# A change to a kernel

A Trainium2 kernel in Tile. Each change is traced through the code before it is run; then its result is given, and at the end why.

## The inputs

From the reference program:

~~~python
D_MODEL = 1024
BATCH = 1
SEQ = 1024
DEPTH = 1
ATT_HEADS = 16
ATT_KV_HEADS = 2
ATT_HEAD_DIM = 64
ATT_WIDTH = ATT_HEADS * ATT_HEAD_DIM
KV_WIDTH = ATT_KV_HEADS * ATT_HEAD_DIM
WINDOW = 128
ATT_BLOCK = 128
REL_BUCKETS = 32
REL_MAX_DIST = 128
SG_GROUPS = 8
SG_CHUNK = 128
SG_WIDTH = 1024
SG_GROUP_DIM = SG_WIDTH // SG_GROUPS
SSM_WIDTH = 2 * D_MODEL
SSM_HEAD_DIM = 64
SSM_HEADS = SSM_WIDTH // SSM_HEAD_DIM
SSM_GROUPS = 4
SSM_STATE = 128
SSM_CONV = 4
SSM_CHUNK = 128
SSM_CONV_DIM = SSM_WIDTH + 2 * SSM_GROUPS * SSM_STATE
N_BRANCHES = 3
IN_SIZES = (ATT_WIDTH, KV_WIDTH, KV_WIDTH, ATT_WIDTH,
            SG_WIDTH, SG_WIDTH, SG_WIDTH,
            SSM_WIDTH, SSM_CONV_DIM, SSM_HEADS,
            N_BRANCHES * D_MODEL)
IN_COLS = sum(IN_SIZES)
EPS = 1e-6
kernel_name = "hybrid_swa_sgu_ssd_gated_merge"
_first_inputs = setup_inputs
_narrow_inputs = setup_inputs
~~~

The reference program's inputs, by name, type and shape:

~~~text
x: float32 [1, 1024, 1024]
w_in: float32 [1, 1024, 13600]
norm_pre: float32 [1, 1024]
norm_post: float32 [1, 1024]
rel_bias: float32 [32, 16]
att_sinks: float32 [1, 16]
sg_ln_g: float32 [1, 1024]
sg_ln_b: float32 [1, 1024]
sg_w: float32 [1, 8, 128, 128]
sg_b: float32 [1, 8, 128]
ssm_conv_w: float32 [1, 4, 3072]
ssm_conv_b: float32 [1, 3072]
ssm_dt_bias: float32 [1, 32]
ssm_a_log: float32 [1, 32]
ssm_d: float32 [1, 32]
ssm_norm_g: float32 [1, 2048]
w_br_att: float32 [1, 1024, 1024]
w_br_sg: float32 [1, 1024, 1024]
w_br_ssm: float32 [1, 2048, 1024]
w_out: float32 [1, 1024, 1024]
~~~

## The kernel

This version passes the check below. Parts that the changes do not touch are left out, as marked.

~~~python
import math
from contextlib import ExitStack
import numpy as np
import concourse.bass as bass
import concourse.tile as tile
from concourse import mybir
from concourse.masks import make_identity
from concourse._compat import with_exitstack
F32 = mybir.dt.float32
F32R = mybir.dt.float32r
AF = mybir.ActivationFunctionType
ALU = mybir.AluOpType
AX = mybir.AxisListType
PSUM = bass.MemoryType.PSUM
DRAM = bass.MemoryType.DRAM
P = 128
S = 1024
D = 1024
NB = S // P
# ... lines 20 to 22 left out
NGATE = 2
NPY = 2
OFF = {}
_o = 0
for _n, _w in (("q", 1024), ("k", 128), ("v", 128), ("za", 1024), ("u", 1024), ("vs", 1024),
               ("zs", 1024), ("zm", 2048), ("x", 2048), ("B", 512), ("C", 512), ("dt", 32),
# ... lines 29 to 32 left out
def hybrid_kernel(ctx, tc, t, out):
    nc = tc.nc
    V, A, G, T = nc.vector, nc.scalar, nc.gpsimd, nc.tensor
    ctx.enter_context(tc.manual_schedule(engines={mybir.EngineType.PE}))
    const = ctx.enter_context(tc.tile_pool(name="const", bufs=1))
    dram = ctx.enter_context(tc.tile_pool(name="dram", bufs=1, space=DRAM))
# ... lines 39 to 45 stand in the diff
    make_identity(nc, ident)
    mhalf_row = const.tile([P, 64], F32, name="mhalf_row")
    mhalf = mhalf_row[:, 0:1]
    V.memset(mhalf, -0.5)
    V.memset(mhalf_row[:, 1:2], 1.0)
    one = mhalf_row[:, 1:2]
    dsk, ng, bcv = mhalf_row[:, 2:18], mhalf_row[:, 18:34], mhalf_row[:, 34:58]
    bst = const.tile([P, NB, 4, 8], F32, name="bst")
    ssum = const.tile([P, 32], F32, name="ssum")
    acs, etot, dth, edec = (const.tile([P, NB, 32], F32, name=nm) for nm in ("acs", "etot", "dth", "edec"))
    y_dr = dram.tile([32, P, S], F32, name="y_dr")
    gate_dr = dram.tile([24, P, S], F32, name="gate_dr")
    acs_dr = dram.tile([2 * P, P], F32, name="acs_dr")
    v_dr = dram.tile([P, NB, P], F32, name="v_dr")
    vs_dr = dram.tile([P, NB, D], F32, name="vs_dr")
# ... lines 61 to 66 stand in the diff
        V.tensor_scalar(dst, src, scale, EPS, op0=ALU.mult, op1=ALU.add)
        G.tensor_tensor(dst, dst, mhalf, op=ALU.pow)
    def load_w(src, pool=wp, bufs=3, eng=V):
        n = src.shape[-1]
        raw = pool.tile([P, n], F32, name="raw", tag="raw", bufs=bufs)
        nc.sync.dma_start(out=raw, in_=src)
        hi = pool.tile([P, n], F32R, name="whi", tag="whi", bufs=bufs)
        lo = pool.tile([P, n], F32R, name="wlo", tag="wlo", bufs=bufs)
        A.copy(hi, raw)
        eng.tensor_tensor(lo, raw, hi.bitcast(F32), op=ALU.subtract)
        return hi, lo
    def ct_unit(src, rhs, evac, cuts=(KT,)):
        def run(ws):
            whi, wlo = ws[0]
            acc = {}
            for k1, half in [(k1, half) for k1 in cuts for half in range(2)]:
                k0 = ([0] + list(cuts))[list(cuts).index(k1)]
                if k0 == 0:
                    acc[half] = psum(ps_mm, "mm")
                ps = acc[half]
                for kt in range(k0, k1):
                    ks = slice(kt * P, (kt + 1) * P)
                    T.matmul(ps, lhsT=whi[:, ks], rhs=rhs(0, kt, half), start=kt == 0, stop=False)
                    T.matmul(ps, lhsT=whi[:, ks], rhs=rhs(1, kt, half), start=False, stop=False)
                    T.matmul(ps, lhsT=wlo[:, ks], rhs=rhs(0, kt, half), start=False, stop=kt == KT - 1)
                if k1 == KT:
                    evac(half, ps)
                yield 5.2 * (k1 - k0) / KT
        return [src], run
    def tc_unit(srcs, lhs, evac, n, mid=None, lead=False):
        def run(ws):
            per = KT // len(ws)
            acc = {}
            plan = [(tt, 0, KT) for tt in range(NB)]
            if lead:
                plan = [(tt, 0, KT - 1) for tt in range(3)] + [(tt, KT - 1, KT) for tt in range(3)] + plan[3:]
            for tt, k0, k1 in plan:
                if k0 == 0:
                    acc[tt] = psum(ps_mm, "mm")
                o = acc[tt][:, :n]
                for kt in range(k0, k1):
                    if mid is not None and kt == KT // 2:
                        mid(tt)
                    whi, wlo = ws[kt // per]
                    ks = slice((kt % per) * n, (kt % per) * n + n)
                    T.matmul(o, lhsT=lhs(0, kt, tt), rhs=whi[:, ks], start=kt == 0, stop=False)
                    T.matmul(o, lhsT=lhs(1, kt, tt), rhs=whi[:, ks], start=False, stop=False)
                    T.matmul(o, lhsT=lhs(0, kt, tt), rhs=wlo[:, ks], start=False, stop=kt == KT - 1)
                if k1 == KT:
                    evac(tt, o)
                yield 2.6 * (k1 - k0) / KT
        return srcs, run
    class Stream:
        def __init__(self):
            self.units, self.loaded, self.cur, self.debt = [], None, None, 0.0
        def add(self, *units):
            self.units.extend(units)
        def _load(self):
            srcs, run = self.units.pop(0)
            return run([load_w(s) for s in srcs])
        def _step(self):
            while True:
                if self.cur is None:
                    if self.loaded is None:
                        if not self.units:
                            return None
                        self.loaded = self._load()
                    self.cur, self.loaded = self.loaded, None
                if self.loaded is None and self.units:
                    self.loaded = self._load()
                c = next(self.cur, None)
                if c is not None:
                    return c
                self.cur = None
        def fill(self, us):
            self.debt += us
            while self.debt > 1.3:
                c = self._step()
                if c is None:
# ... lines 146 to 148 left out
        def drain(self):
            while self._step() is not None:
                pass
            self.debt = 0.0
    st = Stream()
    class PairStream:
# ... lines 155 to 198 stand in the diff
                return None
# ... lines 200 to 212 stand in the diff
                T.matmul(o, lhsT=hi[:, ks], rhs=h0, start=kt == 0, stop=False)
# ... lines 214 to 220 stand in the diff
                if x is o:
                    eng.tensor_tensor(d, d, o, op=op)
                else:
                    eng.tensor_tensor(d, x, d, op=op)
                self.units[u][1](b, t[name])
            if i == 0:
                A.copy(tmp("s1"), o)
            elif i == 1:
                t["u2"] = self.pool.tile([P, 512], F32, name="tu", bufs=1)
                V.tensor_tensor(t["u2"], t["s1"][:, 4:], o, op=ALU.add)
            elif i == 2:
                A.copy(tmp("s5"), o)
                G.tensor_tensor(tmp("u4"), t["u2"], t["s5"][:, 4:], op=ALU.add)
            elif i == 3:
                V.tensor_tensor(tmp("u3"), t["u2"], o, op=ALU.add)
                block(22, G, "s5", t["u3"][:, 4:])
            elif i == 4:
                block(12, V, "u4", o)
            elif i == 5:
# ... lines 240 to 247 stand in the diff
                self._step()
    ph1 = ExitStack()
    edge = ph1.enter_context(tc.tile_pool(name="edge", bufs=1, side="right"))
    wcv = edge.tile([P, 120], F32, name="wcv")[:, 0:96].rearrange("p (t k) -> p t k", k=4)
    hp = ph1.enter_context(tc.tile_pool(name="hp", bufs=1, side="right"))
    hB = {(i, j): [hp.tile([P, 4, 512], F32R, name=f"h{i}{j}{part}") for part in range(2)]
# ... lines 254 to 258 left out
    vsp = tc.tile_pool(name="vsp", bufs=1)
    vsp_open = ExitStack()
    vsp = vsp_open.enter_context(vsp)
    def gate_unit(i):
        def evac(half, ps):
            for f in range(2):
                gt = vsp.tile([P, 256], F32, name="vst", bufs=3)
                A.activation(gt, ps[:, f * 256:(f + 1) * 256], AF.Tanh, scale=0.5)
                c0 = half * 512 + f * 256
                nc.sync.dma_start(out=gate_dr[i, :, c0:c0 + 256], in_=gt)
        return ct_unit(t["w_gate"][i], h_ct, evac)
    def vs_unit(qd):
        def evac(tt, o):
            vt = vsp.tile([P, 256], F32, name="vst", bufs=3)
            A.copy(vt, o)
            V.bn_stats(bst[:, tt, qd, 0:6], o)
            nc.sync.dma_start(out=vs_dr[:, tt, qd * 256:(qd + 1) * 256], in_=vt)
        return tc_unit([t["w_vs"][qd - 1][i] for i in range(2)], h_tc, evac, 256)
    def silu2(dst, ps):
        A.activation(dst, ps, AF.Tanh, scale=0.5)
        V.scalar_tensor_tensor(dst, dst, 1.0, ps, op0=ALU.add, op1=ALU.mult)
    if True:
        with tc.tile_pool(name="xp", bufs=1) as xp:
            gpre = xp.tile([P, D], F32, name="gpre")
            dtr = xp.tile([P, NB, 32], F32, name="dtr")
            dtb = xp.tile([P, 32], F32, name="dtb")
            alog = xp.tile([P, 32], F32, name="alog")
            def load_x(tt):
                xt = xp.tile([P, D], F32, name="xt", bufs=2)
                for i in range(1 if tt else 2):
                    f = slice(i * 512, (i + 1) * 512) if tt == 0 else slice(0, D)
                    nc.sync.dma_start(out=xt[:, f], in_=t["x"][tt * P:(tt + 1) * P, f])
                return xt
            def norm(tt, xt):
                sq = xp.tile([P, D], mybir.dt.bfloat16, name="sq", bufs=1)
                ss = xp.tile([P, 2], F32, name="ss", bufs=2)
# ... lines 295 to 305 left out
            def flip(tt, hh):
                for i in range(2):
# ... lines 308 to 311 left out
                    src = ps.rearrange("p (k s) -> p k s", k=4)
# ... lines 313 to 343 left out
            _, run = tc_unit(None, h_tc, first_evac, 416, mid=first_pre)
# ... lines 345 to 405 left out
    with ExitStack() as es:
        ac = es.enter_context(tc.tile_pool(name="ac", bufs=1, reuse_waits="tile"))
# ... lines 408 to 419 left out
        def q_unit(pr):
            def evac(half, ps):
                if half == 0:
                    qs[pr] = [ac.tile([P, S], F32R, name=f"q{i}", bufs=2) for i in range(2)]
                fs = slice(half * 512, (half + 1) * 512)
                for i in range(2):
                    r = slice(i * 64, (i + 1) * 64)
                    o = slice(64 - i * 64, 128 - i * 64)
                    q = qs[pr][i]
                    A.activation(q[r, fs], ps[r], AF.Copy, scale=0.125)
                    V.scalar_tensor_tensor(q[o, fs], ps[r], 0.125, q[r, fs].bitcast(F32),
                                           op0=ALU.mult, op1=ALU.subtract)
            return ct_unit(t["w_q"][pr], h_ct, evac)
        def za_unit(pr):
            def evac(half, ps):
                if half == 0:
                    za[pr] = ac.tile([P, S], F32, name="za", bufs=2)
                silu2(za[pr][:, half * 512:(half + 1) * 512], ps)
# ... lines 438 to 441 left out
        bias = ac.tile([P, 16, P], F32, name="bias")
# ... lines 443 to 447 left out
        G.affine_select(own, own, pattern=[[0, 2], [-1, P]], compare_op=ALU.is_ge, fill=0.0, base=0,
                        channel_multiplier=1)
# ... lines 450 to 512 left out
        def att_values(n):
# ... lines 514 to 516 left out
            po = psum(ps_ac, "ac")
            for bb in range(2):
                b = b0 + bb
                o = po[:, bb * 256:(bb + 1) * 256]
                ops = [(b, parts[0][0]), (b, parts[1][0])]
# ... lines 522 to 526 left out
            lo = ac.tile([64, 512], F32, name="lo", bufs=1)
# ... lines 528 to 538 left out
        for n in range(32 + 3):
            if n < 32:
                att_scores(n)
                if n % 4 == 0:
                    if n // 4 + 1 < 8:
                        st.add(q_unit(n // 4 + 1), za_unit(n // 4 + 1))
                    else:
                        st.add(*[vs_unit(qd) for qd in range(2, 4)], *[gate_unit(i) for i in range(NGATE)])
# ... lines 547 to 554 left out
    es7 = ExitStack()
    sop = es7.enter_context(tc.tile_pool(name="sop", bufs=1, side="right", reuse_waits="tile"))
    s2, s1, s4 = ([sop.tile([P, 4, 512], F32R, name=f"S{i}{part}") for part in range(2)] for i in (2, 1, 4))
    blocks = [hB[0, 0], s2, s1, hB[1, 0], s4, hB[1, 1], hB[0, 1]]
    def split(to, kt, src):
        hi, lo = (x[:, kt, :] for x in to)
        A.copy(hi, src)
        V.tensor_tensor(lo, src, hi.bitcast(F32), op=ALU.subtract)
    with tc.tile_pool(name="bp", bufs=1, reuse_waits="tile") as bp:
        made = []
        for kt in range(5):
            if kt < 4:
# ... lines 567 to 572 left out
                G.tensor_tensor(x1, r[1, 0], r[1, 1], op=ALU.add)
                G.tensor_tensor(x2, x1, r[0, 0], op=ALU.subtract)
                G.tensor_tensor(x3, r[0, 0], r[1, 0], op=ALU.subtract)
                G.tensor_tensor(x4, r[0, 1], x2, op=ALU.subtract)
                made.append((x1, x2, x3, x4))
            st.fill(10.4)
            if kt > 0:
                x1, x2, _, x4 = made[kt - 1]
                for to, x in ((s1, x1), (s2, x2), (s4, x4)):
                    split(to, kt - 1, x)
        st.drain()
        for kt in range(4):
            split(hB[1, 0], kt, made[kt][2])
    vsp_open.close()
# ... lines 587 to 592 stand in the diff
            d = d[:, 4:]
            A.activation(d, d, AF.Tanh, scale=0.5)
            i, half = NGATE + 2 * n + b % 10 - 1, b // 10 - 1
            nc.sync.dma_start(out=gate_dr[i, :, half * 512:(half + 1) * 512], in_=d)
        return [t["w_gp"][n][k] for k in range(2)], evac
    def chunks(dr, g, half, j):
        return dr[g, half * 4:(half + 1) * 4, :, j, :].rearrange("c p l -> p c l")
# ... lines 600 to 623 stand in the diff
                store(bc_dr, g, half, k, body)
        def evac(b, d):
            half, k = b // 10 - 1, b % 10 - 1
            if half == 1:
                held[k] = d
                return
# ... lines 630 to 780 stand in the diff
        nc.sync.dma_start(out=rs_dr, in_=rt)
    with ExitStack() as es:
        gp = es.enter_context(tc.tile_pool(name="gp", bufs=1, reuse_waits="tile"))
        lng = gp.tile([P, 8], F32, name="lng")
        lnb = gp.tile([P, 8], F32, name="lnb")
        mv = gp.tile([P, NB, 2], F32, name="mv")
        rsv = gp.tile([P, NB], F32, name="rsv")
        ones = gp.tile([P, P], F32, name="ones")
        V.memset(ones, 1.0)
        nc.sync.dma_start(out=lng, in_=t["ln_g"])
        nc.sync.dma_start(out=lnb, in_=t["ln_b"])
        for c in range(NB):
# ... lines 793 to 812 stand in the diff
            nc.sync.dma_start(out=vg, in_=vs_dr[:, :, gs])
            w = gp.tile([P, P], F32, name="sgw", bufs=2)
            nc.sync.dma_start(out=w, in_=t["sg_wT"][:, g, :])
            bb = gp.tile([P, P], F32, name="sgb", bufs=2)
            bcast_load(bb, t["sg_b"][gs])
# ... lines 818 to 826 stand in the diff
            for half in range(2):
                pm = psum(ps_ac, "ac")
                for j in range(4):
                    T.matmul(pm[:, j * P:(j + 1) * P], lhsT=vg[:, half * 4 + j, :], rhs=w, start=True, stop=True)
                yt = gp.tile([P, 4, P], F32, name="yts", bufs=2)
# ... lines 832 to 852 stand in the diff
    def slot(n):
        if n in spare:
            return spare.pop(n)
        k = n % 12
        return [(py if k < NPY else pz).tile([P, S], F32R, name=f"y{i}", tag=f"y{i}_{k}") for i in range(2)]
    rsb = {}
    def load_y(n, eng=V):
        raw = (py if n % 4 < 2 else pz).tile([P, S], F32, name=f"yraw{n % 4 // 2}", bufs=2)
        nc.sync.dma_start(out=raw, in_=y_dr[n])
        if n < 16:
            if n % 4 == 0:
                rsb[0] = py.tile([P, S], F32, name="rsb", bufs=1)
                bcast_load(rsb[0], rs_dr[n // 4 * 8:n // 4 * 8 + 8, :].rearrange("c l -> (c l)"))
            G.tensor_tensor(raw, raw, rsb[0], op=ALU.mult)
        hi, lo = slot(n)
        A.copy(hi, raw)
        eng.tensor_tensor(lo, raw, hi.bitcast(F32), op=ALU.subtract)
        return hi, lo
    ys, pools, merged = {}, [], []
    def br_unit(un, dd):
        gi = (2, 2, 0, 1)[un]
        gt = {}
        def rhs(part, kt, half):
            return ys[un * 8 + kt][part][:, half * 512:(half + 1) * 512]
        def evac(half, ps):
            if half == 0:
                gt[0] = pools[0].tile([P, S], F32, name="gld", bufs=2)
                nc.sync.dma_start(out=gt[0], in_=gate_dr[gi * 8 + dd])
            fs = slice(half * 512, (half + 1) * 512)
            m = merged[dd][:, fs]
            if un == 0:
                V.scalar_tensor_tensor(m, gt[0][:, fs], 1.0, ps, op0=ALU.add, op1=ALU.mult)
            else:
                tm = pools[0].tile([P, 512], F32, name="tm", bufs=2)
                V.scalar_tensor_tensor(tm, gt[0][:, fs], 1.0, ps, op0=ALU.add, op1=ALU.mult)
                V.tensor_tensor(m, m, tm, op=ALU.add)
        return ct_unit(t["w_br"][un * 8 + dd], rhs, evac, (2, 4, 5, 6, 7, KT) if un == dd == 0 else (KT,))
# ... lines 890 to 893 left out
    st.loaded = st._load()
# ... lines 895 to 897 left out
    pz = ctx.enter_context(tc.tile_pool(name="pz", bufs=1, reuse_waits="tile"))
# ... lines 899 to 913 left out
    for kt in range(KT):
        hi, lo = slot(32 + kt)
        A.activation(hi, merged[kt], AF.Copy, scale=0.5)
        V.scalar_tensor_tensor(lo, merged[kt], 0.5, hi.bitcast(F32), op0=ALU.mult, op1=ALU.subtract)
# ... lines 918 to 923 left out
    def o_unit(qd):
        def evac(tt, o):
            cs = slice(qd * 256, (qd + 1) * 256)
            sq = pz.tile([P, 256], F32, name="sqo", bufs=1)
            A.activation(sq, o, AF.Square, accum_out=ssq[:, tt, qd:qd + 1])
            V.tensor_tensor(merged[tt][:, cs], o, gpost[:, cs], op=ALU.mult)
            if qd < 3:
                return
            xt = py.tile([P, D], F32, name="xt2", tag="yraw0", bufs=2)
            nc.sync.dma_start(out=xt, in_=t["x"][tt * P:(tt + 1) * P, :])
            rs = pz.tile([P, 1], F32, name="rso", bufs=2)
            V.tensor_reduce(rs, ssq[:, tt, :], axis=AX.X, op=ALU.add)
            rsqrt(rs, rs, 1.0 / D)
            for i in range(2 if tt == NB - 1 else 1):
                f = slice(i * 512, (i + 1) * 512) if tt == NB - 1 else slice(0, D)
                V.scalar_tensor_tensor(merged[tt][:, f], merged[tt][:, f], rs, xt[:, f],
                                       op0=ALU.mult, op1=ALU.add)
                nc.sync.dma_start(out=out[tt * P:(tt + 1) * P, f], in_=merged[tt][:, f])
# ... lines 942 to 948 left out
def _layout(inp):
# ... lines 950 to 972 left out
    zu = np.stack([cols(OFF["zs"], 1024).reshape(D, 8, P), cols(OFF["u"], 1024).reshape(D, 8, P)], 2)
# ... lines 974 to 1009 left out
~~~

## The check

Each version is built for the chip and then run in the instruction-level simulator with its race detector on. The run must end, and the outputs must be finite and agree with the reference within bounds. A version can fail by a data race, a semaphore race, a deadlock, NaN or inf, wrong values, a read of memory that it has not written, or a refusal by the build. The simulator fills memory that was never written with NaN and refuses most reads of bytes that still belong to an earlier tile. Tile gives a tile its slot at its first write; tiles of one tag take their slots in the order in which the code first writes them, while other ready work may be reordered; a deadlock over slots is found when the kernel is built.

## Change 1, to the kernel above

~~~diff
--- before.py
+++ after.py
@@ -39,7 +39,8 @@
     wp = ctx.enter_context(tc.tile_pool(name="wp", bufs=1))
     ps_mm = ctx.enter_context(tc.tile_pool(name="ps_mm", bufs=3, space=PSUM))
     ps_tr = ctx.enter_context(tc.tile_pool(name="ps_tr", bufs=2, space=PSUM))
-    ps_ac = ctx.enter_context(tc.tile_pool(name="ps_ac", bufs=3, space=PSUM))
+    ac_open = ExitStack()
+    ps_ac = ac_open.enter_context(tc.tile_pool(name="ps_ac", bufs=3, space=PSUM))
     def psum(pool, tag):
         return pool.tile([P, 512], F32, name="ps_" + tag, tag=tag)
     ident = const.tile([P, P], F32, name="ident")
@@ -61,6 +62,7 @@
     rs_dr = dram.tile([32, P], F32, name="rs_dr")
     x_dr, z_dr = (dram.tile([4, NB, P, 4, P], F32, name=nm) for nm in ("x_dr", "z_dr"))
     bc_dr = dram.tile([4, NB, P, 2, P], F32, name="bc_dr")
+    uz_dr = dram.tile([8, P, S], F32, name="uz_dr")
     def bcast_load(dst, src):
         nc.sync.dma_start(out=dst, in_=src.unsqueeze(0).broadcast_to([P, src.shape[-1]]))
     def rsqrt(dst, src, scale):
@@ -155,44 +157,67 @@
         AHEAD = 4
         def __init__(self, pool, lhs):
             self.pool, self.lhs = pool, lhs
-            self.units, self.raw, self.ops, self.slot = [], {}, {}, None
-            self.prepared = self.done = self.loaded = 0
-            self.jobs = []
+            self.units, self.raw, self.b, self.ops, self.slot = [], {}, {}, {}, None
+            self.prepared = self.done = 0
+            self.late = None
+            self.waiting, self.active, self.begun = [], [], []
         def add(self, *units):
             self.units.extend(units)
-        def _load(self, u):
-            raw = []
-            for k in range(2):
+        def _load(self, u, k):
+            if u < len(self.units) and (u, k) not in self.raw:
                 r = wp.tile([P, 1024], F32, name="raw", tag="raw", bufs=3)
                 nc.sync.dma_start(out=r, in_=self.units[u][0][k])
-                raw.append(r)
-            (r1, r2) = raw
-            self.raw[u] = {"B11": r1[:, 0:512], "B12": r1[:, 512:], "B21": r2[:, 0:512], "B22": r2[:, 512:]}
-        def _sum(self, b, out, x, y, op):
-            b[out] = self.pool.tile([P, 512], F32, name="ts", bufs=2)
+                self.raw[u, k] = r
+                b = self.b.setdefault(u, {})
+                b[f"B{k + 1}1"], b[f"B{k + 1}2"] = r[:, 0:512], r[:, 512:]
+        def _sum(self, u, out, x, y, op):
+            b = self.b.get(u, {})
+            if out in b or u >= len(self.units):
+                return
+            if out == "T1":
+                b[out] = b[x]
+            else:
+                b[out] = self.pool.tile([P, 512], F32, name="ts", bufs=2)
             G.tensor_tensor(b[out], b[x], b[y], op=op)
+        def _second(self):
+            if self.late is not None:
+                lo, src, hi = self.late
+                V.tensor_tensor(lo, src, hi.bitcast(F32), op=ALU.subtract)
+                self.late = None
         def _prepare(self, q):
             u, i = divmod(q, 7)
-            while self.loaded <= u:
-                self._load(self.loaded)
-                self.loaded += 1
-            b = self.raw[u]
-            if i == 1:
-                self._sum(b, "T3", "B22", "B12", ALU.subtract)
-                self._sum(b, "T2", "T3", "B11", ALU.add)
-                G.tensor_tensor(b["B12"], b["B12"], b["B11"], op=ALU.subtract)
-                b["T1"] = b["B12"]
+            self._second()
+            if i == 0:
+                for k in range(2):
+                    self._load(u, k)
+                self._sum(u, "T3", "B22", "B12", ALU.subtract)
+                self._sum(u, "T2", "T3", "B11", ALU.add)
+            elif i == 1:
+                self._sum(u, "T1", "B12", "B11", ALU.subtract)
+                self._load(u + 1, 0)
+            elif i == 3:
+                self._load(u + 1, 1)
             elif i == 4:
-                self._sum(b, "T4", "T2", "B21", ALU.subtract)
-            src = b[("B11", "T2", "T1", "T3", "B22", "T4", "B21")[i]]
+                self._sum(u, "T4", "T2", "B21", ALU.subtract)
+            elif i == 6:
+                self._sum(u + 1, "T3", "B22", "B12", ALU.subtract)
+            src = self.b[u][("B11", "T2", "T1", "T3", "B22", "T4", "B21")[i]]
             if q % 2 == 0:
                 self.slot = [wp.tile([P, 1024], F32R, name=n, tag=n, bufs=3) for n in ("whi", "wlo")]
             hi, lo = (x[:, q % 2 * 512:q % 2 * 512 + 512] for x in self.slot)
             A.copy(hi, src)
-            V.tensor_tensor(lo, src, hi.bitcast(F32), op=ALU.subtract)
+            self.late = lo, src, hi
             self.ops[q] = hi, lo
             if i == 6:
-                del self.raw[u]
+                del self.b[u]
+        def _work(self):
+            for _ in range(2 if len(self.waiting) > 3 else 1):
+                while self.waiting and len(self.active) < 2 and (len(self.begun) < 2 or self.begun[-2] not in self.active):
+                    self.active.append(self.waiting.pop(0))
+                    self.begun.append(self.active[-1])
+                for job in list(self.active):
+                    if next(job, None) is None:
+                        self.active.remove(job)
         def _step(self):
             n = 7 * len(self.units)
             if self.done >= n:
@@ -200,13 +225,15 @@
             while self.prepared < min(n, self.done + 1 + self.AHEAD):
                 self._prepare(self.prepared)
                 self.prepared += 1
+            if self.prepared == self.done + 1:
+                self._second()
             u, i = divmod(self.done, 7)
             hi, lo = self.ops.pop(self.done)
+            o = psum(ps_ax, "ax") if self.done % 4 == 3 else psum(ps_mm, "mm")
             self.done += 1
             if i == 0:
                 self.t = {}
             t = self.t
-            o = psum(ps_ac, "ac") if i in (2, 5) else psum(ps_mm, "mm")
             for kt in range(4):
                 ks = slice(kt * P, (kt + 1) * P)
                 h0, h1 = (self.lhs(i, part, kt) for part in range(2))
@@ -214,7 +241,7 @@
                 T.matmul(o, lhsT=hi[:, ks], rhs=h1, start=False, stop=False)
                 T.matmul(o, lhsT=lo[:, ks], rhs=h0, start=False, stop=kt == 3)
             def tmp(name):
-                t[name] = self.pool.tile([P, 516], F32, name="tp", bufs=7)
+                t[name] = self.pool.tile([P, 516], F32, name="tp", bufs=8)
                 return t[name][:, 4:]
             def block(b, eng, name, x, op=ALU.add):
                 d = t[name][:, 4:]
@@ -240,8 +267,7 @@
                 block(21, V, "u3", o, ALU.subtract)
             else:
                 block(11, V, "s1", o)
-            if self.jobs and i in (1, 3, 4, 6):
-                self.jobs.pop(0)()
+            self._work()
             return 2.8
         def run(self, n):
             for _ in range(n):
@@ -587,6 +613,9 @@
     ep = es7.enter_context(tc.tile_pool(name="ep", bufs=1, side="right", reuse_waits="tile"))
     ap_open = ExitStack()
     ap = ap_open.enter_context(tc.tile_pool(name="ap", bufs=1, side="right", reuse_waits="tile"))
+    ac_open.close()
+    ps_ac = ctx.enter_context(tc.tile_pool(name="ps_a2", bufs=2, space=PSUM))
+    ps_ax = ctx.enter_context(tc.tile_pool(name="ps_ax", bufs=1, space=PSUM))
     pst = PairStream(ep, lambda i, part, kt: blocks[i][part][:, kt, :])
     def gate_pair(n):
         def evac(b, d):
@@ -600,24 +629,49 @@
     def store(dr, g, half, j, d):
         nc.sync.dma_start(out=chunks(dr, g, half, j), in_=d.rearrange("p (c l) -> p c l", c=4))
     def z_pair(g, n):
-        def evac(b, d):
-            d = d[:, 4:]
-            th = ap.tile([P, 512], F32, name="acc", bufs=3)
+        def silu(b, d):
+            th = ap.tile([P, 512], F32, name="acc", bufs=2)
             A.activation(th, d, AF.Tanh, scale=0.5)
+            yield 1
             V.scalar_tensor_tensor(d, th, 1.0, d, op0=ALU.add, op1=ALU.mult)
             store(z_dr, g, b // 10 - 1, 2 * n + b % 10 - 1, d)
+        def evac(b, d):
+            pst.waiting.append(silu(b, d[:, 4:]))
         return [t["w_zm"][2 * g + n][k] for k in range(2)], evac
+    def zu_pair(g):
+        us = {}
+        def silu(half, d, u):
+            th = ap.tile([P, 512], F32, name="acc", bufs=2)
+            A.activation(th, d, AF.Tanh, scale=0.5)
+            yield 1
+            V.scalar_tensor_tensor(d, th, 1.0, d, op0=ALU.add, op1=ALU.mult)
+            yield 1
+            V.scalar_tensor_tensor(d, u, 0.5, d, op0=ALU.mult, op1=ALU.mult)
+            nc.sync.dma_start(out=uz_dr[g, :, half * 512:(half + 1) * 512], in_=d)
+        def evac(b, d):
+            half, d = b // 10 - 1, d[:, 4:]
+            if b in (12, 22):
+                us[half] = d
+            else:
+                pst.waiting.append(silu(half, d, us.pop(half)))
+        return [t["w_zu"][g][k] for k in range(2)], evac
     def conv_pair(g, n):
         held = {}
         def conv(half, k, d):
             ti = g * 4 + 2 * n + k if n < 2 else 16 + 4 * k + g
             body = d[:, 4:]
-            acc = ap.tile([P, 512], F32, name="acc", bufs=3)
+            acc = ap.tile([P, 512], F32, name="acc", bufs=2)
             A.activation(acc, body, AF.Identity, scale=wcv[:, ti, 3:4], bias=bcv[:, ti:ti + 1])
+            yield 1
             for tap in range(3):
                 V.scalar_tensor_tensor(acc, d[:, 1 + tap:513 + tap], wcv[:, ti, tap:tap + 1], acc,
                                        op0=ALU.mult, op1=ALU.add)
-            silu2(body, acc)
+                if tap == 1:
+                    yield 1
+            yield 1
+            A.activation(body, acc, AF.Tanh, scale=0.5)
+            yield 1
+            V.scalar_tensor_tensor(body, body, 1.0, acc, op0=ALU.add, op1=ALU.mult)
             if n < 2:
                 store(x_dr, g, half, 2 * n + k, body)
             else:
@@ -630,151 +684,156 @@
             V.memset(d[:, 1:4], 0.0)
             d1 = held.pop(k)
             V.tensor_copy(d1[:, 1:4], d[:, 513:516])
-            pst.jobs.append(lambda: conv(0, k, d))
-            pst.jobs.append(lambda: conv(1, k, d1))
+            pst.waiting += [conv(0, k, d), conv(1, k, d1)]
         return [t["w_xbc"][3 * g + n][k] for k in range(2)], evac
     def hb(x, c, g):
         return x[:, c, g * 8:(g + 1) * 8].unsqueeze(2).broadcast_to([P, 8, 64])
     v8 = lambda x: x.rearrange("p (h d) -> p h d", h=8)
     v4 = lambda x: x.rearrange("p (j l) -> p j l", j=4)
-    with tc.tile_pool(name="mp", bufs=1, reuse_waits="tile") as mp:
+    gates = iter(range((24 - NGATE) // 2))
+    zu = iter(range(8))
+    for g, kinds in enumerate(("xzxzxg", "xzxzxgg", "xzxzxgg", "xzxzxgg", "uuuuuuuugggg")):
+        cv, z = iter((2, 0, 1)), iter(range(2))
+        for kind in kinds:
+            pst.add(conv_pair(g, next(cv)) if kind == "x" else z_pair(g, next(z)) if kind == "z"
+                    else zu_pair(next(zu)) if kind == "u" else gate_pair(next(gates)))
+    with tc.tile_pool(name="mp", bufs=1, reuse_waits="tile") as mp, tc.manual_schedule(
+            engines={mybir.EngineType.DVE, mybir.EngineType.Activation, mybir.EngineType.Pool, mybir.EngineType.SP}):
         gmask = mp.tile([P, P], F32, name="gmask")
         V.memset(gmask, 0.25)
         G.affine_select(gmask, gmask, pattern=[[1, P]], compare_op=ALU.is_ge, fill=0.0, base=0,
                         channel_multiplier=-1)
         state = mp.tile([P, 512], F32, name="st")
-        class Mix:
-            def __init__(self, g):
-                self.g, self.x, self.m, self.ea = g, None, None, None
-            def load_x(self, c):
-                self.x = mp.tile([P, 4, P], F32, name="xch")
-                nc.sync.dma_start(out=self.x, in_=x_dr[self.g, c])
-                self.bc = mp.tile([P, 2, P], F32, name="bcch")
-                nc.sync.dma_start(out=self.bc, in_=bc_dr[self.g, c])
-            def load_z(self, c):
-                self.z = mp.tile([P, 4, P], F32, name="zch")
-                nc.sync.dma_start(out=self.z, in_=z_dr[self.g, c])
-            def load_a(self, c):
-                rows = acs_dr[c * 32 + self.g * 8:c * 32 + self.g * 8 + 8, :]
-                self.m = []
+        xs, bcs, zz, segs, eas = {}, {}, {}, {}, {}
+        def load_x(n):
+            xs[n] = mp.tile([P, 4, P], F32, name="xch")
+            nc.sync.dma_start(out=xs[n], in_=x_dr[n // 8, n % 8])
+            bcs[n] = mp.tile([P, 2, P], F32, name="bcch", bufs=2)
+            nc.sync.dma_start(out=bcs[n], in_=bc_dr[n // 8, n % 8])
+        def load_z(n):
+            zz[n] = mp.tile([P, 4, P], F32, name="zch")
+            nc.sync.dma_start(out=zz[n], in_=z_dr[n // 8, n % 8])
+        def load_a(n):
+            g, c = divmod(n, 8)
+            rows = acs_dr[c * 32 + g * 8:c * 32 + g * 8 + 8, :]
+            segs[n] = []
+            for i in range(2):
+                seg = mp.tile([P, 4, P], F32, name="seg", bufs=2)
+                src = rows[i * 4:(i + 1) * 4].rearrange("h l -> (h l)").unsqueeze(0).broadcast_to([P, 4 * P])
+                nc.sync.dma_start(out=seg.rearrange("p h l -> p (h l)"), in_=src)
+                segs[n].append(seg)
+            if c > 0:
+                eas[n] = mp.tile([P, 4, P], F32, name="ea")
                 for i in range(2):
-                    seg = mp.tile([P, 4, P], F32, name="seg", bufs=2)
-                    src = rows[i * 4:(i + 1) * 4].rearrange("h l -> (h l)").unsqueeze(0).broadcast_to([P, 4 * P])
-                    nc.sync.dma_start(out=seg.rearrange("p h l -> p (h l)"), in_=src)
-                    self.m.append(seg)
-                if c > 0:
-                    self.ea = mp.tile([P, 4, P], F32, name="ea")
-                    for i in range(2):
-                        src = rows.rearrange("(j i) l -> i j l", i=2)[i].unsqueeze(0).broadcast_to([64, 4, P])
-                        nc.sync.dma_start(out=self.ea[i * 64:(i + 1) * 64], in_=src)
-            def local(self, c):
-                g = self.g
-                bT, cT = self.bc[:, 0, :], self.bc[:, 1, :]
-                pg = psum(ps_tr, "tr")
-                T.matmul(pg[:, 0:P], lhsT=bT, rhs=cT, start=True, stop=True)
-                T.transpose(pg[:, P:2 * P], bT, ident)
-                px = psum(ps_tr, "tr")
+                    src = rows.rearrange("(j i) l -> i j l", i=2)[i].unsqueeze(0).broadcast_to([64, 4, P])
+                    nc.sync.dma_start(out=eas[n][i * 64:(i + 1) * 64], in_=src)
+        def chunk(n):
+            g, c = divmod(n, 8)
+            seg = segs[n]
+            def relu(i):
                 for j in range(4):
-                    T.transpose(px[:, j * P:(j + 1) * P], self.x[:, j, :], ident)
-                gt = mp.tile([P, P], F32, name="gtm")
-                V.tensor_tensor(gt, pg[:, 0:P], gmask, op=ALU.mult)
-                self.b = mp.tile([P, P], F32, name="btok")
-                V.tensor_copy(self.b, pg[:, P:2 * P])
-                self.xd = mp.tile([P, 512], F32, name="xdt")
-                V.tensor_tensor(v8(self.xd), v8(px), hb(dth, c, g), op=ALU.mult)
-                self.cT = mp.tile([P, P], F32, name="cT")
-                if c > 0:
-                    A.copy(self.cT, cT)
-                if c + 1 < NB:
-                    self.xe = mp.tile([P, 512], F32, name="xde")
-                    G.tensor_tensor(v8(self.xe), v8(self.xd), hb(edec, c, g), op=ALU.mult)
-                self.y = mp.tile([P, 4, P], F32, name="y", bufs=2)
+                    A.activation(seg[i][:, j, :], seg[i][:, j, :], AF.Relu, scale=-1.0,
+                                 bias=acs[:, c, g * 8 + i * 4 + j:g * 8 + i * 4 + j + 1])
+            def local(i):
+                V.tensor_tensor(seg[i], seg[i], gt.unsqueeze(1).broadcast_to([P, 4, P]), op=ALU.mult)
+            x, bc = xs.pop(n), bcs.pop(n)
+            bT, cT = bc[:, 0, :], bc[:, 1, :]
+            pg = psum(ps_tr, "tr")
+            T.matmul(pg[:, 0:P], lhsT=bT, rhs=cT, start=True, stop=True)
+            T.transpose(pg[:, P:2 * P], bT, ident)
+            px = psum(ps_tr, "tr")
+            for j in range(4):
+                T.transpose(px[:, j * P:(j + 1) * P], x[:, j, :], ident)
+            gt = mp.tile([P, P], F32, name="gtm")
+            V.tensor_tensor(gt, pg[:, 0:P], gmask, op=ALU.mult)
+            b = mp.tile([P, P], F32, name="btok")
+            V.tensor_copy(b, pg[:, P:2 * P])
+            xd = mp.tile([P, 512], F32, name="xdt")
+            V.tensor_tensor(v8(xd), v8(px), hb(dth, c, g), op=ALU.mult)
+            y = mp.tile([P, 4, P], F32, name="y", bufs=2)
+            for j in range(4):
+                A.activation(y[:, j, :], x[:, j, :], AF.Copy, scale=dsk[:, g * 4 + j:g * 4 + j + 1])
+            yield
+            if c + 1 < NB:
+                load_x(n + 1)
+                xe = mp.tile([P, 512], F32, name="xde")
+                G.tensor_tensor(v8(xe), v8(xd), hb(edec, c, g), op=ALU.mult)
+            relu(0)
+            yield
+            A.activation(seg[0], seg[0], AF.Exp, scale=-1.0)
+            relu(1)
+            yield
+            local(0)
+            A.activation(seg[1], seg[1], AF.Exp, scale=-1.0)
+            if c > 0:
+                A.activation(eas[n], eas[n], AF.Exp)
+            if g < 3:
+                yield
+            local(1)
+            if c > 0:
+                po = psum(ps_ac, "ac")
                 for j in range(4):
-                    A.activation(self.y[:, j, :], self.x[:, j, :], AF.Copy, scale=dsk[:, g * 4 + j:g * 4 + j + 1])
-                for i, seg in enumerate(self.m):
-                    for j in range(4):
-                        A.activation(seg[:, j, :], seg[:, j, :], AF.Relu, scale=-1.0,
-                                     bias=acs[:, c, g * 8 + i * 4 + j:g * 8 + i * 4 + j + 1])
-                    A.activation(seg, seg, AF.Exp, scale=-1.0)
-                    V.tensor_tensor(seg, seg, gt.unsqueeze(1).broadcast_to([P, 4, P]), op=ALU.mult)
-                if c > 0:
-                    A.activation(self.ea, self.ea, AF.Exp)
-            def scan(self, c):
-                g, y = self.g, self.y
-                if c > 0:
-                    po = psum(ps_ac, "ac")
-                    for j in range(4):
-                        js = slice(j * P, (j + 1) * P)
-                        T.matmul(po[:, js], lhsT=state[:, js], rhs=self.cT, start=True, stop=True)
-                if c + 1 < NB:
-                    pn = psum(ps_ac, "ac")
-                    T.matmul(pn, lhsT=self.b, rhs=self.xe, start=True, stop=True)
-                pd = psum(ps_ac, "ac")
-                for h in range(8):
-                    r = slice((h % 2) * 64, (h % 2) * 64 + 64)
-                    T.matmul(pd[r, (h // 2) * P:(h // 2 + 1) * P], lhsT=self.xd[:, h * 64:(h + 1) * 64],
-                             rhs=self.m[h // 4][:, h % 4, :], start=True, stop=True)
-                if c > 0:
-                    t1 = mp.tile([P, 4, P], F32, name="t1")
-                    V.scalar_tensor_tensor(t1, v4(po), 0.5, self.ea, op0=ALU.mult, op1=ALU.mult)
-                if c + 1 < NB:
-                    if c == 0:
-                        A.copy(state, pn)
-                    else:
-                        G.tensor_tensor(v8(state), v8(state), hb(etot, c, g), op=ALU.mult)
-                        V.tensor_tensor(state, state, pn, op=ALU.add)
-                V.tensor_tensor(y, y, v4(pd), op=ALU.add)
-                if c > 0:
-                    G.tensor_tensor(y, y, t1, op=ALU.add)
-                G.tensor_tensor(y, y, self.z, op=ALU.mult)
-                sq = mp.tile([P, 4, P], F32, name="t1")
-                A.activation(sq, y, AF.Square)
-                for j in range(4):
-                    A.activation(y[:, j, :], y[:, j, :], AF.Copy, scale=ng[:, g * 4 + j:g * 4 + j + 1])
-                G.tensor_tensor(sq[:, 0:2, :], sq[:, 0:2, :], sq[:, 2:4, :], op=ALU.add)
-                self.ss = mp.tile([P, P], F32, name="ssy")
-                G.tensor_tensor(self.ss, sq[:, 0, :], sq[:, 1, :], op=ALU.add)
-                nc.sync.dma_start(out=y_dr[g * 4:(g + 1) * 4, :, c * P:(c + 1) * P].rearrange("j p s -> p j s"), in_=y)
-            def sums(self, c):
-                pn = psum(ps_tr, "tr")
-                T.matmul(pn[:, 0:1], lhsT=self.ss, rhs=one, start=True, stop=True)
-                A.copy(ssum[:, self.g * 8 + c:self.g * 8 + c + 1], pn[:, 0:1])
-        gates = iter(range((24 - NGATE) // 2 - 1))
-        def group(g, order):
-            cv, z = iter((2, 0, 1)), iter(range(2))
-            for kind in order:
-                pst.add(conv_pair(g, next(cv)) if kind == "x" else z_pair(g, next(z)) if kind == "z"
-                        else gate_pair(next(gates)))
-        group(0, "xxzxz")
+                    js = slice(j * P, (j + 1) * P)
+                    T.matmul(po[:, js], lhsT=state[:, js], rhs=cT, start=True, stop=True)
+                t1 = mp.tile([P, 4, P], F32, name="t1")
+                V.scalar_tensor_tensor(t1, v4(po), 0.5, eas.pop(n), op0=ALU.mult, op1=ALU.mult)
+            if c + 1 < NB:
+                pn = psum(ps_ac, "ac")
+                T.matmul(pn, lhsT=b, rhs=xe, start=True, stop=True)
+                if c == 0:
+                    A.copy(state, pn)
+                else:
+                    G.tensor_tensor(v8(state), v8(state), hb(etot, c, g), op=ALU.mult)
+            yield
+            pd = psum(ps_ac, "ac")
+            for h in range(8):
+                r = slice((h % 2) * 64, (h % 2) * 64 + 64)
+                T.matmul(pd[r, (h // 2) * P:(h // 2 + 1) * P], lhsT=xd[:, h * 64:(h + 1) * 64],
+                         rhs=seg[h // 4][:, h % 4, :], start=True, stop=True)
+            if 0 < c < NB - 1:
+                V.tensor_tensor(state, state, pn, op=ALU.add)
+            V.tensor_tensor(y, y, v4(pd), op=ALU.add)
+            if c > 0:
+                G.tensor_tensor(y, y, t1, op=ALU.add)
+            if c + 1 < NB:
+                load_a(n + 1)
+            yield
+            G.tensor_tensor(y, y, zz.pop(n), op=ALU.mult)
+            yield
+            if c + 1 < NB:
+                load_z(n + 1)
+            sq = mp.tile([P, 4, P], F32, name="t1")
+            A.activation(sq, y, AF.Square)
+            yield
+            G.tensor_tensor(sq[:, 0:2, :], sq[:, 0:2, :], sq[:, 2:4, :], op=ALU.add)
+            G.tensor_tensor(sq[:, 0, :], sq[:, 0, :], sq[:, 1, :], op=ALU.add)
+            yield
+            pn = psum(ps_tr, "tr")
+            T.matmul(pn[:, 0:1], lhsT=sq[:, 0, :], rhs=one, start=True, stop=True)
+            A.copy(ssum[:, n:n + 1], pn[:, 0:1])
+            for j in range(4):
+                A.activation(y[:, j, :], y[:, j, :], AF.Copy, scale=ng[:, g * 4 + j:g * 4 + j + 1])
+            if g < 3:
+                yield
+            nc.sync.dma_start(out=y_dr[g * 4:(g + 1) * 4, :, c * P:(c + 1) * P].rearrange("j p s -> p j s"), in_=y)
+        begin = {}
         for g in range(4):
-            group(g + 1, "xzxzxgg" if g < 2 else "xzxzxg" if g == 2 else "ggggg")
-            if g == 0:
-                pst.run(33)
-            mix = Mix(g)
-            mix.load_x(0)
-            mix.load_a(0)
-            pst.run(2)
             for c in range(NB):
-                mix.load_z(c)
-                mix.local(c)
-                if c + 1 < NB:
-                    mix.load_x(c + 1)
-                pst.run(4)
-                if pst.done % 7 in (3, 6):
-                    pst.run(1)
-                if c > 0:
-                    mix.sums(c - 1)
-                mix.scan(c)
-                if c + 1 < NB:
-                    mix.load_a(c + 1)
-                    pst.run(1)
-            pst.run(2)
-            mix.sums(NB - 1)
-            while pst.done < 7 * len(pst.units) - (2 if g < 3 else 0):
-                pst.run(1)
+                begin[46 + 49 * g + (6 if g < 3 else 5) * c] = g * 8 + c
+        running = []
+        while running or begin:
+            if pst.done % 49 == 42 and pst.done // 49 < 4:
+                n = pst.done // 49 * 8
+                load_x(n)
+                load_z(n)
+                load_a(n)
+            if pst.done in begin:
+                running.append(chunk(begin.pop(pst.done)))
+            running = [job for job in running if next(job, running) is not running]
+            pst.run(1)
         V.tensor_scalar(ssum, ssum, 1.0 / 2048.0, EPS, op0=ALU.mult, op1=ALU.add)
         G.tensor_tensor(ssum, ssum, mhalf.broadcast_to([P, 32]), op=ALU.pow)
-        rt = mp.tile([32, P], F32, name="ssy")
+        rt = mp.tile([32, P], F32, name="gtm")
         ps = psum(ps_tr, "tr")
         T.transpose(ps[0:32, 0:P], ssum, ident)
         A.copy(rt, ps[0:32, 0:P])
@@ -793,20 +852,7 @@
             V.bn_aggr(mv[:, c, :], bst[:, c, :, 0:6])
         V.tensor_scalar(rsv, mv[:, :, 1], EPS, None, op0=ALU.add)
         G.tensor_tensor(rsv, rsv, mhalf.broadcast_to([P, NB]), op=ALU.pow)
-        zs, sg = {}, {}
-        def zu_unit(g):
-            us = {}
-            def evac(b, d):
-                half, d = b // 10 - 1, d[:, 4:]
-                if b in (12, 22):
-                    us[half] = d
-                    return
-                th = ap.tile([P, 512], F32, name="acc", bufs=3)
-                A.activation(th, d, AF.Tanh, scale=0.5)
-                V.scalar_tensor_tensor(d, th, 1.0, d, op0=ALU.add, op1=ALU.mult)
-                zs[g, half] = gp.tile([P, 512], F32, name="zs", bufs=4)
-                V.scalar_tensor_tensor(zs[g, half], us.pop(half), 0.5, d, op0=ALU.mult, op1=ALU.mult)
-            return [t["w_zu"][g][k] for k in range(2)], evac
+        sg = {}
         def sg_load(g):
             gs = slice(g * P, (g + 1) * P)
             vg = gp.tile([P, NB, P], F32, name="vg", bufs=2)
@@ -818,9 +864,11 @@
             G.affine_select(w, w, pattern=[[1, P]], compare_op=ALU.is_ge, fill=0.0, base=0, channel_multiplier=-1)
             G.tensor_tensor(vg, vg, mv[:, :, 0:1].broadcast_to([P, NB, P]), op=ALU.subtract)
             V.tensor_tensor(vg, vg, rsv.unsqueeze(2).broadcast_to([P, NB, P]), op=ALU.mult)
-            sg[g] = vg, w, bb
+            uz = gp.tile([P, S], F32, name="uz", bufs=2)
+            nc.sync.dma_start(out=uz, in_=uz_dr[g])
+            sg[g] = vg, w, bb, uz
         def sg_mix(g):
-            vg, w, bb = sg.pop(g)
+            vg, w, bb, uz = sg.pop(g)
             pw = psum(ps_tr, "tr")
             T.matmul(pw[:, 0:P], lhsT=ones, rhs=w, start=True, stop=True)
             V.scalar_tensor_tensor(bb, pw[:, 0:P], lnb[:, g:g + 1], bb, op0=ALU.mult, op1=ALU.add)
@@ -832,21 +880,15 @@
                 V.scalar_tensor_tensor(yt, pm.rearrange("p (j s) -> p j s", j=4), lng[:, g:g + 1],
                                        bb.unsqueeze(1).broadcast_to([P, 4, P]), op0=ALU.mult, op1=ALU.add)
                 ytf = yt.rearrange("p j s -> p (j s)")
-                V.tensor_tensor(ytf, ytf, zs.pop((g, half)), op=ALU.mult)
+                V.tensor_tensor(ytf, ytf, uz[:, half * 512:(half + 1) * 512], op=ALU.mult)
                 nc.sync.dma_start(out=y_dr[24 + g, :, half * 512:(half + 1) * 512], in_=ytf)
+        left = 7 * len(pst.units) - 4 - pst.done
+        sg_load(0)
         for g in range(8):
-            pst.add(zu_unit(g))
-        for g in range(9):
-            if g < 8:
-                sg_load(g)
-                pst.run(4)
-            else:
-                pst.add(gate_pair((24 - NGATE) // 2 - 1))
-                pst.run(3)
-            if g > 0:
-                sg_mix(g - 1)
-            if g < 8:
-                pst.run(3)
+            pst.run((left * (g + 1)) // 8 - (left * g) // 8)
+            if g < 7:
+                sg_load(g + 1)
+            sg_mix(g)
     ap_open.close()
     py = ctx.enter_context(tc.tile_pool(name="py", bufs=1, reuse_waits="tile"))
     spare = {}
~~~

### Trace

1. The diff, hunk by hunk.
 - `ps_ac` moves to its own stack, `ac_open`.
 - `uz_dr` [8,128,1024] is added in DRAM.
 - `PairStream`: loads come one raw at a time, the `lo` subtraction is deferred in `late`, and job generators have at most two active. PSUM is `ps_ax` when `done % 4 == 3`, else `ps_mm`. `tp` goes from 7 to 8.
 - `ps_ac` closes; `ps_a2` (2 banks) and `ps_ax` (1) open.
 - `z_pair`, `zu_pair` and `conv_pair` become generators; `acc` goes from 3 to 2.
 - All units are added up front. `Mix` becomes `chunk(n)` under a manual order for DVE, Activation, Pool and SP.
 - `rt` uses tag `gtm`. The gate section loads `uz` from DRAM instead of keeping `zs`.

2. PSUM count. Before the switch: 3+2+3 = 8 banks. After: 3+2+2+1 = 8, with the last-opened PSUM pool closed first. The Trainium skill gives 8 banks per partition, so this fits exactly. `psum` takes the pool as an argument, so the rebound `ps_ac` is read at call time.

3. Raw buffers, 3 slots. Order is r0(u), r1(u), r0(u+1) at i=1, r1(u+1) at i=3.
 - r0(u+1) takes the slot of r1(u-1). Its last reader is the deferred subtraction of B21 (i=6), issued by `self._second()` at the head of i=0.
 - r1(u+1) takes the slot of r0(u). Its last reader is the deferred T1 subtraction (i=2), issued at the head of i=3, before the load.
 Each load follows its slot's last reader in the code.

4. `ts`, 2 slots: T3, T2, T4, then T3(u+1).
 - T4 at i=4 takes T3's slot; T3's late read is flushed at that call's head.
 - T3(u+1) at i=6 takes T2's slot, last read by T4.
 - T2(u+1) takes T4's slot; T4's late read is flushed at i=6.
 T1 overwrites B12 only after T3 has read it: `b[out] = b[x]` runs at i=1, T3 at i=0 or earlier.

5. `whi`/`wlo`, 3 slots of two halves. Preparing q = done+4 (even) takes the slot of q-6 and q-5 = done-1, whose matmuls are issued. Is the deferred `lo` ever missing at its matmul? Units are 6+7+7+7+12 = 39, n = 273. The last `lo` stays pending until done = 272, where `self.prepared == self.done + 1` flushes it before the matmuls.

6. Does a job outlive its `tp` slot? There are 4 tiles per unit, so 8 slots mean two units. Conv unit at steps 0..6: two jobs enter at step 4 and run segments 1..5 at steps 4..8. The other two enter at 6 and start at 9. The following z unit adds one job at each of steps 10, 11, 12, 13. At 13 `len(self.waiting) > 3` gives two passes: the conv jobs finish, then two silus start. Step 14 writes the next `s1`, whose old tile finished at 13. The silus end at 16, before step 21. With a gate unit between, the conv jobs also end at 13. A u unit's jobs end at relative step 8. The slots hold.

7. `acc`, 2 slots. Job k+2 begins only if `self.begun[-2] not in self.active`, so job k has issued all its uses. A short silu overtaking a conv is covered by the same test.

8. Are stores traced before loads? Group 0's last conv unit is unit 4 (steps 28..34), with jobs done at step 41. `load_x(0)` comes at done = 42. Group 1: unit 10 starts at 70, jobs end at 83, load at 91. Its last z unit starts at 63 and ends at 72. `zu` unit 7 starts at 238, storing by 246. The `mp` loop ends at done = 237: chunk 31 starts at 228 and has 9 segments. `left` = 32, so `sg_load(7)` comes at 265, and `sg_load(0)` at 237 against a store near 197. Each DRAM read follows its write, and both are Tile accesses to DRAM tiles.

9. Chunk tiles, interval 6, segments 0..10, older job first.
 - `xch`: read in 0, reloaded in 1. `bcch` has 2 slots; n+2 loads at t+7, last read at t+4.
 - `seg`: read by `pd` in 5, reloaded after it. `ea`: last read in 4.
 - `t1`: the square is read by the matmul at t+9; the next `t1` is at t+10. For g=3 both fall at t+8, where the older job runs first.
 - `y`, 2 slots: stored by t+10 (t+8 for g=3), rewritten at t+12 (t+10).
 - `btok`, `gtm`, `xdt` are last read in 4, 4, 5, rewritten at t+6. For g=3 they are read by t+4, rewritten at t+5.

10. Group boundary, the hard place. Chunk 7 starts at 88. At done = 91 it has run segments 0..2, yet `load_z(8)` is issued. `zch` has one slot, and zz[7] is read by `G.tensor_tensor(y, y, zz.pop(n)...)` in segment 6, step 94. SP is in order, so it stalls until Pool reaches step 94. Does Pool, or what feeds it, need an SP instruction behind that load?
 - Raw loads occur when preparing q%7 = 1 or 3. Steps 91..94 prepare q = 95..98 (i = 4,5,6,0), so there are none. T3 for unit 14, in preparing 97, needs loads issued at steps 88 and 90, ahead of `load_z(8)`.
 - Gate unit 12 stores at steps 87..90, also ahead.
 - `load_a(8)` waits for segment 5 of chunk 7 (step 93), and its data is first used from 96.
 - Chunk 6's `y` store at step 92 sits behind, but its slot is wanted only at 95.
 - Chunk 7 has its z and segs from steps 89 and 87.
 No cycle closes. Boundaries 140 and 189 repeat this modulo 49, preceded by two gate units.

11. PSUM in chunks, 2 slots of `ac`: `po` is read by `t1` at once. `pn` is read by the copy, or by the state add after `pd`, which takes `po`'s slot. The next `po` comes after that add. `ps_tr` tiles are evacuated in their own segment. State order is `po` read, Pool multiply, DVE add, next `po` at t+10.

12. Operands: Pool touches only SBUF; its row sum is in place on the same elements. `cT` is now read straight from `bc`, the same fp32 values. The squares precede the `ng` scaling as before. `next(job, running) is not running` keeps a bare yield and drops a finished job. Gates total 1+2+2+2+4 = 11; begin keys are distinct, the last 228.

13. Space in the `mp` phase, bytes per partition: const (visible) 6016, wp 36864, edge 480, hp 65536, sop 49152, ep 16512+4096+2048 = 22656, ap 4096, mp 26112. The sum is 210912 against about 212992. The earlier version gives 210896, so growth is 16 bytes plus padding, and hidden const tiles are not counted. In the gate section `uz` 8192 replaces `zs` 8192. After `ap` closes, `ep` is 2064 larger beside `py`, and the lines deciding what coexists there are left out.

14. Tail: 4 steps remain, as before (59 of the old final 63 were run). The hidden lines that finish them cannot be checked. The last u job ends at 246, before `ap` closes.

15. Weighing: no fault was found. The riskiest access is the early `load_z` into the single `zch`, closed by the load schedule `elif i == 3: self._load(u + 1, 1)`, which leaves SP nothing needed during those four steps. Residual risk is hidden space beside `py` and how the builder treats the nested manual order. The forecast is a pass.

Verdict before the run: it passes the check (chance of passing: 79 in 100).

### Result

The version passed the check. It also gave the right result on a Trainium2 chip.

## Why change 1 passed

A near version produced NaN or inf:

~~~text
NonfiniteError: x_dr_94 has 16384 nan elements, 25%
~~~

From that version to this one:

~~~diff
--- before.py
+++ after.py
@@ -693,5 +693,5 @@
     gates = iter(range((24 - NGATE) // 2))
     zu = iter(range(8))
-    for g, kinds in enumerate(("xzxzxg", "xzxzxgg", "xzxzxgg", "xzxzxgg", "ggguuuuuuuug")):
+    for g, kinds in enumerate(("xzxzxg", "xzxzxgg", "xzxzxgg", "xzxzxgg", "uuuuuuuugggg")):
         cv, z = iter((2, 0, 1)), iter(range(2))
         for kind in kinds:
@@ -820,8 +820,8 @@
         for g in range(4):
             for c in range(NB):
-                begin[45 + 49 * g + (6 if g < 3 else 5) * c] = g * 8 + c
+                begin[46 + 49 * g + (6 if g < 3 else 5) * c] = g * 8 + c
         running = []
         while running or begin:
-            if pst.done % 49 == 41 and pst.done // 49 < 4:
+            if pst.done % 49 == 42 and pst.done // 49 < 4:
                 n = pst.done // 49 * 8
                 load_x(n)
~~~

The tightest place is the first read of `x_dr`. Group 0's last conv unit runs at steps 28 to 34. Its k=1 jobs enter at step 32 and run through 36. The k=0 jobs start at 37, and their fifth segment, with `store(x_dr, g, half, 2 * n + k, body)`, is issued at step 41. `if pst.done % 49 == 42 and pst.done // 49 < 4:` calls `load_x(0)` only after that step.

The near version tested for 41, at the loop's head, before `pst.run(1)` issued step 41. Its load of chunk 0 took 128·4·128 = 65536 elements with j = 2 unwritten. That is 128·128 = 16384 elements, 25%, exactly the message.

The rule is from the code and the message: Tile orders a DRAM read only after writes already issued, and unwritten bytes are NaN. Later groups have slack: group 1's jobs end at 83, and its load comes at 91.

The near order `"ggguuuuuuuug"` would also break two reads of `uz_dr`. The unit before the last u unit issues its second store at step 260, and `sg_load(6)` falls at 260, before that step. The last u unit runs at 259 to 265 and stores at 266 and 267, but `sg_load(7)` falls at 264 (not run: the message stops earlier). `"uuuuuuuugggg"` puts the last store at 246, and the load at 265.

The trace in hindsight. The forecast was right. Step 8 decided it: "jobs done at step 41. `load_x(0)` comes at done = 42", a margin of one step that the near version removes. Its uz counts also hold (197 against 237, 246 against 265). The final weighing names `load_z` into `zch` as the riskiest access; the near run shows a thinner margin at `x_dr`, which step 8 had already closed. Steps 13 and 14 rested on left-out lines. The result settles the doubts of steps 13 to 15 for this build: the space beside `py`, the nested manual order and the four tail steps.

To carry over. When stores move into deferred jobs and loads are keyed to a step counter, compute the step that issues the last store and whether the load's test stands before or after that step's work. Do this separately for the first group, where the schedule is shortest, and for every later consumer when unit order changes.
